# A change to a kernel

A Trainium2 kernel in Tile for eight cores. Each change is traced through the code before it is run; then its result is given, and at the end why.

## The inputs

From the reference program:

~~~python
D_MODEL = 1024
BATCH = 1
SEQ = 512
DEPTH = 1
N_META = 16
D_FF = 2816
RET_HEADS = 4
RET_DK = 256
RET_DV = 512
RET_CHUNK = 128
ATT_HEADS = 8
ATT_DH = 128
IDX_HEADS = 8
IDX_DH = 64
TOPK_MAX = 256
DSA_QBLOCK = 32
ROPE_THETA = 10000.0
EPS = 1e-6
RET_QK = RET_HEADS * RET_DK
RET_V = RET_HEADS * RET_DV
ATT_W = ATT_HEADS * ATT_DH
IDX_Q = IDX_HEADS * IDX_DH
IN_SPLITS = (RET_QK, RET_QK, RET_V, RET_V, ATT_W, ATT_W, ATT_W, IDX_Q, IDX_DH, IDX_HEADS, D_MODEL, D_MODEL)
D_IN = sum(IN_SPLITS)
kernel_name = 'hybrid_retention_dsa_macaron'
_drawn_inputs = setup_float32
def setup_float32(seed: int = 0) -> dict:
    key = jax.random.key(0)
    ks = jax.random.split(key, 16)
    f32 = jnp.float32
    def dense(k, fan_in, fan_out):
        return jax.random.normal(k, (DEPTH, fan_in, fan_out), f32) * fan_in ** -0.5
    def gain(k, shape):
        return 1.0 + 0.02 * jax.random.normal(k, shape, f32)
    return {
        'x': jax.random.normal(ks[0], (BATCH, SEQ, D_MODEL), f32),
        'meta_tokens': jax.random.normal(ks[1], (N_META, D_MODEL), f32),
        'ffn1_norm': gain(ks[2], (DEPTH, D_MODEL)),
        'ffn1_w_gate': dense(ks[3], D_MODEL, D_FF),
        'ffn1_w_up': dense(ks[4], D_MODEL, D_FF),
        'ffn1_w_down': dense(ks[5], D_FF, D_MODEL),
        'mix_norm': gain(ks[6], (DEPTH, D_MODEL)),
        'w_in': dense(ks[7], D_MODEL, D_IN),
        'w_ret_out': dense(ks[8], RET_V, D_MODEL),
        'w_att_out': dense(ks[9], ATT_W, D_MODEL),
        'w_mix_out': dense(ks[10], D_MODEL, D_MODEL),
        'ffn2_norm': gain(ks[11], (DEPTH, D_MODEL)),
        'ffn2_w_gate': dense(ks[12], D_MODEL, D_FF),
        'ffn2_w_up': dense(ks[13], D_MODEL, D_FF),
        'ffn2_w_down': dense(ks[14], D_FF, D_MODEL),
        'final_norm': gain(ks[15], (D_MODEL,)),
    }
def setup_float32(seed=0):
    import zlib
    import numpy as np
    out = dict(_drawn_inputs(seed))
    spreads = {}
    factors = {'ffn1_norm': 5.001, 'mix_norm': 3.563, 'ffn2_norm': 7.467, 'final_norm': 2.86}
    for name, (base, spread) in spreads.items():
        noise = np.random.default_rng([zlib.crc32(name.encode()), seed]).standard_normal(out[name].shape)
        drawn = base * np.exp(spread * noise) if base else spread * noise
        out[name] = __import__('jax').numpy.asarray(drawn.astype(out[name].dtype))
    for name, factor in factors.items():
        out[name] = (out[name] * factor).astype(out[name].dtype)
    return out
def setup_inputs():
    return {k: jnp.asarray(v).astype(jnp.bfloat16) for k, v in setup_float32(0).items()}
~~~

## The kernel

This version passes the check below. Parts that the changes do not touch are left out, as marked.

~~~python
import ml_dtypes
import numpy as np
import concourse.bass as bass
from concourse import mybir
from concourse.kernels.custom_comms import mesh
from concourse.kernels.custom_comms.operand import DstId, remote_transfer
from concourse.libnrt import PhysicalAddress, get_dma_mask_from_physical, logical_to_physical_core_id
BF = mybir.dt.bfloat16
HF = mybir.dt.float16
F32 = mybir.dt.float32
ALU = mybir.AluOpType
ACTF = mybir.ActivationFunctionType
AX = mybir.AxisListType
N_META = 16
SEQ = 512
T = SEQ + N_META
EPS = 1e-6
NEG = -1e30
HALVES = ((0, 256), (256, 272))
NT = (32, 34)
O_RQ, O_RK, O_RV, O_RG = 0, 1024, 2048, 4096
O_AQ, O_AK, O_AV = 6144, 7168, 8192
O_IQ, O_IK, O_IW, O_GR, O_GA = 9216, 9728, 9792, 9800, 10824
def input_shard_spec():
    c = ("core_a", "core_b", "hbm")
    return {
        "ffn1_w_gate": (None, None, c),
        "ffn1_w_up": (None, None, c),
        "ffn1_w_down": (None, c, None),
        "ffn2_w_gate": (None, None, c),
        "ffn2_w_up": (None, None, c),
        "ffn2_w_down": (None, c, None),
        "w_ret_out": (None, c, None),
    }
def _tables():
# ... lines 36 to 39 left out
    def rope(d, reps, pp):
        f = (10000.0 ** (-np.arange(0, d, 2, dtype=np.float64) / d)).astype(np.float32)
        ang = (f[:, None] * pp.astype(np.float32)[None, :]).astype(np.float64)
        return np.stack([np.tile(np.cos(ang), (reps, 1)), np.tile(np.sin(ang), (reps, 1))], 1)
# ... lines 44 to 79 left out
def kernel(tc, ins, outs):
    nc = tc.nc
    groups = [list(range(8))]
    tabs = {k: nc.inline_tensor(np.ascontiguousarray(v), name="tab_" + k) for k, v in _tables().items()}
    pid = nc.sync.partition_id()
    pidv = nc.vector.partition_id()
    pidt = nc.tensor.partition_id()
    def xchg(out, in_, stream, rearrange=None, repeat=None, sizes=None):
        mesh.tile_mesh_einops_device(
            tc, out, in_, rearrange=rearrange, repeat=repeat, sizes=sizes, replica_groups=groups, stream=stream
        )
    def swap_pair(out, in_):
# ... lines 92 to 111 left out
    ):
        def acc(shape, dt=F32, name="acc"):
            return PS.tile(shape, dt, name=name, tag="acc")
        def aux(shape, dt=F32, name="aux"):
            return PX.tile(shape, dt, name=name, tag="aux")
        def tf(shape, name):
            return TM.tile(shape, F32, name=name, tag="f", bufs=4)
        def th(shape, name, dt=HF):
            return TM.tile(shape, dt, name=name, tag="h", bufs=8)
        gate = [None]
        def raw(i):
            return getattr(i, "ins", i)
        def after(inst):
            gate[0] = raw(inst)
        def load(out, in_, eng=None):
            d = (eng or nc.sync).dma_start(out=out, in_=in_)
            if gate[0] is not None:
                tc.add_manual_dep(
                    raw(d),
                    gate[0].name,
                    mybir.DependencyInfo(mybir.DependencyClass.Sync, mybir.DependencyReason.DATA),
                    reason="pace the loads",
                )
                gate[0] = None
            return d
        mm = nc.tensor.matmul
        TT = nc.vector.tensor_tensor
        act_fn = nc.scalar.activation
        def table(name):
            nc.scalar.preload_act_table_set(name)
        LNEXP, SILU, ARS = "natural_log_exp_and_others", "silu_and_others", "abs_reciprocal_sqrt_and_small"
        bigA = S.tile([128, 2, 8, T], BF, name="bigA", tag="A")
        xT, xsq = bigA[:, 0], bigA[:, 1]
        bigB = S.tile([128, 2, 8 * T], HF, name="bigB", tag="B")
        part1 = bigB[:, 1]
        bigC = S.tile([128, 2, 8 * T], HF, name="bigC", tag="C")
        rcv1, u1 = bigC[:, 0], bigC[:, 1]
        bigD = S.tile([128, 2, 8 * T], HF, name="bigD", tag="D")
        u2 = bigD[:, 0]
        wiq = bigD[:, 1, 0:4096].bitcast(BF).rearrange("p (k f) -> p k f", k=8)
        act1 = S.tile([128, 3 * T], HF, name="act1", tag="act")
        def region(ap, hf, k=8):
            lo, n = HALVES[hf]
            return ap[:, k * lo : k * (lo + n)]
        def half(ap, hf, k=8):
            return region(ap, hf, k).rearrange("p (k t) -> p k t", k=k)
        def blocks(ap, hf):
            return region(ap, hf).rearrange("p (R k t) -> p R k t", R=8, k=8)
        with tc.manual_schedule(engines={mybir.EngineType.PE, mybir.EngineType.Activation, mybir.EngineType.SP}):
            nrm = S.tile([32, 128], BF, name="nrm")
            nc.sync.dma_start(out=nrm[0:8, :], in_=ins["ffn1_norm"][0].rearrange("(k p) -> k p", p=128))
            trib = S.tile([128, 2, 128], BF, name="trib")
            nc.scalar.dma_start(out=trib[:], in_=tabs["trib"][:])
            wg1 = W.tile([128, 8, 352], BF, name="wg1", tag="wg")
            wu1 = W.tile([128, 8, 352], BF, name="wu1", tag="wu")
            wd1 = W.tile([128, 3, 1024], BF, name="wd1", tag="wd")
            wgr = ins["ffn1_w_gate"][0].rearrange("(k p) f -> p k f", p=128)
            wur = ins["ffn1_w_up"][0].rearrange("(k p) f -> p k f", p=128)
            def load_gu(kk, eng):
                load(wg1[:, 2 * kk : 2 * kk + 2, :], wgr[:, 2 * kk : 2 * kk + 2, :], eng)
                load(wu1[:, 2 * kk : 2 * kk + 2, :], wur[:, 2 * kk : 2 * kk + 2, :], eng)
            for kk in range(4):
                nc.sync.dma_start_transpose(
                    out=xT[:, 2 * kk : 2 * kk + 2, 0:SEQ], in_=ins["x"][0][:, 256 * kk : 256 * kk + 256]
                )
            nc.sync.dma_start_transpose(out=xT[:, :, SEQ:T], in_=ins["meta_tokens"][:, :])
            for kk in range(4):
                load_gu(kk, nc.sync if kk > 1 else nc.scalar)
            def load_down(wd, src):
                load(wd[:, 0:2, :], src[0:256, :].rearrange("(j p) d -> p j d", p=128))
                load(wd[32:128, 2, :], src[256:352, :])
            eyes = S.tile([128, 2, 128], HF, name="eyes")
            load(eyes[:], tabs["eyes"][:])
            for i, nm in enumerate(("mix_norm", "ffn2_norm", "final_norm")):
                v = ins[nm] if nm == "final_norm" else ins[nm][0]
                load(nrm[8 * i + 8 : 8 * i + 16, :], v.rearrange("(k p) -> k p", p=128))
            eye16, i4 = eyes[:, 0, :], eyes[:, 1, :]
            tri, eyeb = trib[:, 0, :], trib[:, 1, :]
            nc.gpsimd.memset(wd1[0:32, 2, :], 0.0)
            load_down(wd1, ins["ffn1_w_down"][0])
            win = ins["w_in"][0].rearrange("(k p) f -> p k f", p=128)
            def load_win(name, off, n, mul=None, div=1, tag=None):
                t = W.tile([128, 8, n], BF, name=name, tag=tag or name)
                idx = off if mul is None else (pid // div if div > 1 else pid) * mul + off
                load(t[:], win[:, :, bass.ds(idx, n)] if mul is not None else win[:, :, off : off + n])
                return t
            wik = W.tile([128, 8, 2, 64], BF, name="wik")
            load(wik[:, :, 0, :], win[:, :, O_IK : O_IK + 64])
            load(wik[:, :, 1, :], win[:, :, O_IK : O_IK + 64])
            rot = S.tile([128, 2, 128], HF, name="rot")
            load(rot[:], tabs["rot"][:])
            ctab = {
                "att": S.tile([128, 2, T], HF, name="c_att", tag="c_att"),
                "ret": S.tile([128, 2, T], BF, name="c_ret", tag="c_ret"),
            }
            cown = S.tile([128, 2, 64], HF, name="cown")
            load(cown[:], tabs["idx_own"][bass.ds(pid, 1)].rearrange("o p c t -> (o p) c t"))
            wak = load_win("wak", O_AK, 128, 128)
            load(ctab["att"][:], tabs["att"][:])
            wiw = load_win("wiw", O_IW, 8)
            load(wiq, win[:, :, O_IQ : O_IQ + 512])
            onesb = S.tile([128, 128], BF, name="onesb")
            nc.gpsimd.memset(onesb[:], 1.0)
            epst = S.tile([128, 1], F32, name="epst")
            nc.vector.memset(epst[:], EPS)
            gT = S.tile([128, 32], F32, name="gT")
            def gains(i):
                return gT[:, 8 * i : 8 * i + 8]
            def gain_b(i, n):
                return gains(i).unsqueeze(2).to_broadcast([128, 8, n])
            zb = S.tile([128, 512], BF, name="zb")
            nc.vector.memset(zb[:], 0.0)
            def warm(n):
                wps = aux([128, 512], name="warm")
                for _ in range(n):
                    mm(wps[:], lhsT=onesb[:], rhs=zb[:], start=True, stop=True, skip_group_check=True)
            pg = aux([128, 8], BF)
            nc.tensor.transpose(pg[:], nrm[0:8, :], eyeb[0:8, 0:8])
            warm(6)
            nc.vector.tensor_copy(out=gT[:, 0:8], in_=pg[:])
            def rsqrt_act(out, in_, scale):
                act_fn(out=out, in_=in_, func=ACTF.Abs_reciprocal_sqrt, scale=scale, bias=epst[0 : out.shape[0], :])
            table(ARS)
            u1b = half(u1, 1)
            for k in range(8):
                g = gT[:, k : k + 1]
                nc.vector.tensor_scalar(out=half(u1, 0)[:, k, :], in0=xT[:, k, 0:256], scalar1=g, scalar2=None, op0=ALU.mult)
                nc.vector.tensor_scalar(
                    out=u1b[:, k, :].rearrange("p (S t) -> p S t", S=8)[:, :, 0:32],
                    in0=xT[:, k, 256:512].rearrange("p (S t) -> p S t", S=8), scalar1=g, scalar2=None, op0=ALU.mult,
                )
                if k < 7:
                    act_fn(out=xsq[:, k, 0:SEQ], in_=xT[:, k, 0:SEQ], func=ACTF.Square)
                else:
                    TT(out=xsq[:, k, 0:SEQ], in0=xT[:, k, 0:SEQ], in1=xT[:, k, 0:SEQ], op=ALU.mult)
            act_fn(out=xsq[:, :, SEQ:T], in_=xT[:, :, SEQ:T], func=ACTF.Square)
            for j in range(2):
                TT(
                    out=u1b[:].rearrange("p k (S t) -> p k S t", S=8)[:, :, :, 32 + j],
                    in0=xT[:, :, SEQ:T].rearrange("p k (S t) -> p k S t", S=8)[:, :, :, j], in1=gain_b(0, 8), op=ALU.mult,
                )
            r1 = S.tile([128, T], HF, name="r1")
            r1b = r1[:, 256:T].rearrange("p (S t) -> p S t", S=8)
            ss1 = [aux([128, 272], name=f"ss1{hf}") for hf in range(2)]
            def ss_mm(k):
                for hf, (lo, n) in enumerate(HALVES):
                    mm(ss1[hf][:, 0:n], lhsT=onesb[:], rhs=xsq[:, k, lo : lo + n], start=k == 0, stop=k == 7)
            xown = S.tile([128, 8 * 66], BF, name="xown")
            xo = [xown[:, 0:256].rearrange("p (k t) -> p k t", k=8), xown[:, 256:528].rearrange("p (k t) -> p k t", k=8)]
            nc.vector.tensor_copy(out=xo[0], in_=xT[:, :, bass.ds(pidv * 32, 32)])
            nc.vector.tensor_copy(out=xo[1][:, :, 0:32], in_=xT[:, :, bass.ds(pidv * 32 + 256, 32)])
            nc.vector.tensor_copy(out=xo[1][:, :, 32:34], in_=xT[:, :, bass.ds(pidv * 2 + SEQ, 2)])
            fcols = ((0, 128), (128, 128), (224, 128))
            def gate_up(j, u, wg, wu, n, post, first=acc):
                f0, fn = fcols[j]
                pp = []
                for w in (wg, wu):
                    a = first([128, 272], name="gu")
                    first = acc
                    for k in range(8):
                        last = mm(a[:, 0:n], lhsT=w[:, k, f0 : f0 + fn], rhs=u(k), start=k == 0, stop=k == 7)
                    pp.append(a)
                post(pp[0][:, 0:n], pp[1][:, 0:n])
                return last
            def swiglu(g, u, dst, dt):
                s = th([128, 272], "gs", dt)
                n = g.shape[1]
                act_fn(out=s[:, 0:n], in_=g, func=ACTF.Silu)
                TT(out=dst, in0=s[:, 0:n], in1=u, op=ALU.mult)
            def swiglu1(g, u, dst, r):
                t, s = th([128, 272], "gr"), th([128, 272], "gs")
                n = g.shape[1]
                TT(out=t[:, 0:n], in0=g, in1=r, op=ALU.mult)
                act_fn(out=s[:, 0:n], in_=t[:, 0:n], func=ACTF.Silu)
                TT(out=s[:, 0:n], in0=s[:, 0:n], in1=r, op=ALU.mult)
                TT(out=dst, in0=s[:, 0:n], in1=u, op=ALU.mult)
            def down(ds, wd, act, dst, n, scale):
                for d in ds:
                    a = acc([128, 272], name="dn")
                    for j in range(3):
                        mm(a[:, 0:n], lhsT=wd[:, j, d * 128 : d * 128 + 128], rhs=act[:, j, :], start=j == 0, stop=j == 2)
                    src = a[:, 0:n].rearrange("p (S t) -> p S t", S=8)
                    if d % 2 == 0:
                        last = nc.scalar.mul(out=dst[:, :, d, :], in_=src, mul=scale)
                    else:
                        last = nc.vector.tensor_scalar(out=dst[:, :, d, :], in0=src, scalar1=scale, scalar2=None, op0=ALU.mult)
                return last
            def gu1(j, first=acc):
                dst = half(act1[:], 1, 3)[:, j, :]
                return gate_up(
                    j, lambda k: u1b[:, k, :], wg1, wu1, 272, lambda g, u: swiglu1(g, u, dst, r1[:, 256:T]), first
                )
            def down1(hf, ds):
                return down(ds, wd1, half(act1[:], hf, 3), blocks(part1, hf), HALVES[hf][1], 0.5)
            def e1(hf):
                xchg(
                    region(rcv1, hf).rearrange("p (R f) -> p R f", R=8), region(part1, hf).rearrange("p (S f) -> p S f", S=8),
                    f"e1{hf}", rearrange="R p S f -> S p R f",
                )
            h1own = S.tile([128, 8, 64], F32, name="h1own")
            uown = S.tile([128, 8, 2, 64], HF, name="uown", tag="uown")
            u2o = S.tile([128, 8 * 66], HF, name="u2o")
            def reduce1(hf):
                n = 8 * NT[hf]
                hp = acc([128, 8, NT[hf]], name="hp")
                flat = hp[:].rearrange("p k t -> p (k t)")
                mm(flat, lhsT=eyeb, rhs=xo[hf].rearrange("p k t -> p (k t)"), start=True, stop=False)
                rv = region(rcv1, hf).rearrange("p (R f) -> p R f", R=8)
                for r in range(8):
                    last = mm(flat, lhsT=eye16, rhs=rv[:, r, :], start=False, stop=r == 7)
                hsq = th([128, 8, NT[hf]], "hsq", BF)
                act_fn(out=hsq[:], in_=hp[:], func=ACTF.Square)
                hg = tf([128, 8, NT[hf]], "hg")
                TT(out=hg[:], in0=hp[:], in1=gain_b(1, NT[hf]), op=ALU.mult)
                return hp, hsq, hg, last
            def finish1(hf, st):
                hp, hsq, hg, _ = st
                nt = NT[hf]
                ps = aux([128, 34], name="ss2")
                for k in range(8):
                    mm(ps[:, 0:nt], lhsT=onesb[:], rhs=hsq[:, k, :], start=k == 0, stop=k == 7)
                r2 = TM.tile([128, 1, 34], F32, name="r2", tag="r2", bufs=2)
                rsqrt_act(r2[:, 0, 0:nt], ps[:, 0:nt], 1.0 / 1024)
                uo = u2o[:, 0:256] if hf == 0 else u2o[:, 256:528]
                o = uo.rearrange("p (k t) -> p k t", k=8)
                TT(out=o, in0=hg[:], in1=r2[:, :, 0:nt].to_broadcast([128, 8, nt]), op=ALU.mult)
                xchg(region(u2, hf).rearrange("p (R f) -> p R f", R=8), uo, f"e2{hf}", repeat="R p f -> S p R f")
                for b in range(2):
                    nc.vector.tensor_copy(out=uown[:, :, b, hf * 32 : hf * 32 + 32], in_=o[:, :, 0:32])
                nc.scalar.copy(out=h1own[:, :, hf * 32 : hf * 32 + 32], in_=hp[:, :, 0:32])
            gua = [[acc([128, 256], name="gua") for _ in range(2)] for _ in range(3)]
            for k in range(8):
                for j, (f0, fn) in enumerate(fcols):
                    for w, a in zip((wg1, wu1), gua[j]):
                        mm(a[:], lhsT=w[:, k, f0 : f0 + fn], rhs=half(u1, 0)[:, k, :], start=k == 0, stop=k == 7)
                if k in (5, 7):
                    for kk in range(k - 5, k - 1) if k == 5 else range(4, 8):
                        ss_mm(kk)
            rsqrt_act(r1[:, 0:256], ss1[0][:, 0:256], 1.0 / 1024)
            rsqrt_act(r1b[:, :, 0:32], ss1[1][:, 0:256].rearrange("p (S t) -> p S t", S=8), 1.0 / 1024)
            rsqrt_act(r1b[:, :, 32:34], ss1[1][:, 256:272].rearrange("p (S t) -> p S t", S=8), 1.0 / 1024)
            table(SILU)
            for j in range(3):
                swiglu1(gua[j][0][:], gua[j][1][:], half(act1[:], 0, 3)[:, j, :], r1[:, 0:256])
            pg2 = aux([128, 32], BF)
            nc.tensor.transpose(pg2[:], nrm[:], eyeb[0:32, 0:32])
            nc.vector.tensor_copy(out=gT[:, 8:32], in_=pg2[:, 8:32])
            wao = S.tile([128, 8, 1024], BF, name="wao", tag="A")
            def load4(w, nm, qs):
                for q in qs:
                    sl = slice(2 * q, 2 * q + 2)
                    load(w[:, sl, :], ins[nm][0].rearrange("(k p) d -> p k d", p=128)[:, sl, :])
            after(gu1(0, aux))
            load4(wao, "w_att_out", range(2))
            down1(0, range(8))
            e1(0)
            m1 = gu1(1)
            after(m1)
            wv = W.tile([128, 8, 384], BF, name="wv")
            load(wv[:, :, 0:256], win[:, :, bass.ds(pid * 256 + O_RV, 256)])
            load(wv[:, :, 256:384], win[:, :, bass.ds(pid * 128 + O_AV, 128)])
            waq = load_win("waq", O_AQ, 128, 128)
            gu1(2)
            table(ARS)
            st0 = reduce1(0)
            down1(1, range(2))
            finish1(0, st0)
            down1(1, range(2, 8))
            e1(1)
            def u2c(hf, k, meta=False):
                v = blocks(u2, hf)[:, :, k, :]
                return v if meta or hf == 0 else v[:, :, 0:32]
            pend = []
            def flush():
                q = pend[:]
                pend.clear()
                for f in q:
                    f()
            def proj(w, hf, meta=False, name="pj"):
                a = acc([128, 272], name=name)
                n = 272 if meta and hf else 256
                for k in range(8):
                    last = mm(a[:, 0:n], lhsT=w(k), rhs=u2c(hf, k, meta), start=k == 0, stop=k == 7)
                proj.last = last
                flush()
                return a[:, 0:n]
            def tabv(ap, hf, meta):
                if hf == 0:
                    return ap[:, 0:256].rearrange("p (R t) -> p R t", R=8)
                v = ap[:, 256:528].rearrange("p (R t) -> p R t", R=8)
                return v if meta else v[:, :, 0:32]
            def b3(ap):
                return ap.rearrange("p (R t) -> p R t", R=8)
            def evac16(a):
                n = a.shape[1]
                x = th([128, 272], "x16")
                nc.scalar.copy(out=x[:, 0:n], in_=a)
                return x[:, 0:n]
            def rope_rot(out, x16, cos, sin, ridx, mout=None):
                n = x16.shape[1]
                def go():
                    p = aux([128, 272], name="rotp")
                    mm(p[:, 0:n], lhsT=rot[:, ridx, :], rhs=x16, start=True, stop=True)
                    t1, t2 = th([128, 272], "rt1"), th([128, 272], "rt2")
                    TT(out=b3(t1[:, 0:n]), in0=b3(x16), in1=cos, op=ALU.mult)
                    TT(out=b3(t2[:, 0:n]), in0=b3(p[:, 0:n]), in1=sin, op=ALU.mult)
                    if mout is None:
                        TT(out=out, in0=t1[:, 0:n], in1=t2[:, 0:n], op=ALU.add)
                    else:
                        for o, sl in ((out, slice(0, 32)), (mout, slice(32, 34))):
                            TT(out=b3(o), in0=b3(t1[:, 0:n])[:, :, sl], in1=b3(t2[:, 0:n])[:, :, sl], op=ALU.add)
                pend.append(go)
            ikown = S.tile([128, 64], HF, name="ikown")
            ikall = S.tile([128, 8, 64], HF, name="ikall", tag="ikT")
            kv = S.tile([128, 512 + 656], HF, name="kv", tag="kv")
            nc.gpsimd.memset(kv[:, 1040:1168], 0.0)
            aqT = S.tile([128, SEQ], HF, name="aqT")
            vR = S.tile([128, 4, 256], BF, name="vR")
            vRm = S.tile([16, 256], BF, name="vRm")
            def do_ak(hf):
                a = proj(lambda k: wak[:, k, :], hf, meta=True)
                ct = ctab["att"]
                o = 512 * hf
                rope_rot(
                    kv[:, o : o + 256], evac16(a), tabv(ct[:, 0, :], hf, True), tabv(ct[:, 1, :], hf, True), 0,
                    mout=kv[:, 768:784] if hf else None,
                )
            def natural(hf):
# ... lines 440 to 454 left out
            def do_v(hf, mid=None):
                un = uns[hf] if hf in uns else natural(hf)
                for t in range(2):
                    a = acc([128, 384], name="pv")
# ... lines 459 to 461 left out
                    if mid is not None:
                        mid()
                        mid = None
                    o = (256 if hf == 0 else 784) + 128 * t
                    nc.scalar.copy(out=kv[:, o : o + 128], in_=a[:, 256:384])
                    nc.scalar.copy(out=vR[:, 2 * hf + t, :], in_=a[:, 0:256])
# ... lines 468 to 473 left out
            def do_aq(hf):
                a = proj(lambda k: waq[:, k, :], hf)
                ct = ctab["att"]
                lo = HALVES[hf][0]
                rope_rot(aqT[:, lo : lo + 256], evac16(a), tabv(ct[:, 0, :], hf, False), tabv(ct[:, 1, :], hf, False), 0)
            qkb = S.tile([128, 2, 2, T], BF, name="qkb", tag="c_idx")
            qk = qkb[:, 0]
            def do_rqk(w, dst, hf, meta):
                lo = HALVES[hf][0]
                xx = []
                for m in range(2):
                    a = proj(lambda k: w[:, k, m * 128 : m * 128 + 128], hf, meta=meta)
                    n = a.shape[1]
                    x = th([128, 272], f"xr{m}", BF)
                    nc.scalar.copy(out=x[:, 0:n], in_=a)
                    xx.append(b3(x[:, 0:n]))
                c = tabv(ctab["ret"][:, 0, :], hf, meta)
                s = tabv(ctab["ret"][:, 1, :], hf, meta)
                t = [b3(th([128, 272], f"xt{i}", BF)[:, 0:n]) for i in range(4)]
                nc.vector.tensor_tensor(out=t[1], in0=xx[1], in1=s, op=ALU.mult)
                nc.vector.tensor_tensor(out=t[3], in0=xx[0], in1=s, op=ALU.mult)
# ... lines 495 to 502 left out
            rgT = S.tile([128, 2, SEQ], BF, name="rgT", tag="rgT")
            gt = S.tile([128, 2, SEQ], BF, name="gt")
            def do_rg(hf):
                lo = HALVES[hf][0]
                for m in range(2):
                    a = proj(lambda k: wrg[:, k, m * 128 : m * 128 + 128], hf)
                    act_fn(out=rgT[:, m, lo : lo + 256], in_=a, func=ACTF.Silu)
            def do_gates(hf):
                lo = HALVES[hf][0]
                for m in range(2):
                    a = proj(lambda k: wgt[:, k, m, :], hf)
                    act_fn(out=gt[:, m, lo : lo + 256], in_=a, func=ACTF.Tanh, scale=0.5)
            kvall = S.tile([128, 8 * 1168], HF, name="kvall", tag="C")
            kvh = [kvall[:, 0:4096].rearrange("p (R f) -> p R f", R=8), kvall[:, 4096:9344].rearrange("p (R f) -> p R f", R=8)]
            qown = S.tile([128, 8, 2, 32], HF, name="qown")
            gown = S.tile([128, 8, 4, 32], BF, name="gown")
            iqT = S.tile([128, 4, 2, 64], HF, name="iqT")
            nc.gpsimd.memset(iqT[:], 0.0)
            dgw = S.tile([128, 4, 128], HF, name="dgw", tag="dgw")
            iqs = {}
            def iq_a():
# ... lines 524 to 527 left out
                for k in range(8):
                    mm(pq[:, 4, :], lhsT=wik[:, k, :, :], rhs=uown[:, k, 0, :], start=k == 0, stop=k == 7)
                iqr = th([128, 5, 64], "iqr")
                nc.scalar.copy(out=iqr[:], in_=pq[:])
                pw = aux([128, 8], name="pw")
                for k in range(8):
                    mm(pw[:], lhsT=uown[:, k, :, :].rearrange("p b t -> p (b t)"), rhs=wiw[:, k, :], start=k == 0, stop=k == 7)
                wsel = S.tile([128, 4], F32, name="wsel")
# ... lines 536 to 542 left out
                def go():
# ... lines 544 to 547 left out
                    )
                    it1, it2 = th([128, 5, 64], "it1"), th([128, 5, 64], "it2")
                    TT(out=it1[:], in0=iqr[:], in1=cown[:, 0:1, :].to_broadcast([128, 5, 64]), op=ALU.mult)
                    TT(out=it2[:], in0=pq2[:], in1=cown[:, 1:2, :].to_broadcast([128, 5, 64]), op=ALU.mult)
# ... lines 552 to 558 left out
            def score_pair(m, sms_):
                sm = acc([128, SEQ], name="sm")
                mm(sm[:], lhsT=iqT[:, m, :, :].rearrange("p b t -> p (b t)"), rhs=ikall[:].rearrange("p R (h t) -> p h R t", h=2), start=True, stop=True)
                rl = th([128, SEQ], "rl")
                act_fn(out=rl[:], in_=sm[:], func=ACTF.Relu)
                sms_.append(rl)
            def combine(m, rl):
                if m == 0:
                    sc[0] = acc([128, SEQ], name="sc")
                mm(sc[0][:], lhsT=dgw[:, m, :], rhs=rl[:], start=m == 0, stop=m == 3)
            msk = S.tile([128, SEQ], F32, name="msk")
            def topk():
                sfull = S.tile([128, SEQ], F32, name="sfull", tag="sfull")
                TT(out=sfull[:], in0=sc[0][:], in1=mask[:], op=ALU.add)
                wk = [S.tile([128, 256], F32, name=f"wk{i}") for i in range(2)]
                nc.vector.tensor_copy(out=wk[0][0:64, :], in_=sfull[0:64, 0:256])
                nc.vector.tensor_copy(out=wk[0][64:128, :], in_=sfull[64:128, 256:512])
                tops = S.tile([128, 16, 8], F32, name="tops")
# ... lines 577 to 581 left out
                tb = S.tile([64, 128], F32, name="tb")
                nc.vector.tensor_copy(out=tb[:], in_=tops[64:128, :, :].rearrange("p a b -> p (a b)"))
                thr = S.tile([128, 1], F32, name="thr")
                tmx = S.tile([64, 128], F32, name="tmx")
# ... lines 586 to 593 left out
            mask = S.tile([128, SEQ], F32, name="mask", tag="mask")
            load(mask[:], tabs["mask"][bass.ds(pid, 1)].rearrange("o p k -> (o p) k"))
            wqk = W.tile([128, 8, 256], BF, name="wqk", tag="wg")
# ... lines 597 to 608 left out
            wgt = W.tile([128, 8, 2, 128], BF, name="wgt")
            load(wgt[:, :, 0, :], win[:, :, bass.ds(pid * 128 + O_GR, 128)])
            load(wgt[:, :, 1, :], win[:, :, bass.ds(pid * 128 + O_GA, 128)])
            kdec = S.tile([128, 5], F32, name="kdec")
            load(kdec[:], tabs["kdec"][bass.ds(pid // 2, 1)].rearrange("o p c -> (o p) c"))
            tdec = S.tile([64, 8], F32, name="tdec")
            load(tdec[:], tabs["tdec"][bass.ds(pid, 1)].rearrange("o p c -> (o p) c"))
            wro = W.tile([128, 2, 1024], BF, name="wro", tag="wd")
            load(wro[:], ins["w_ret_out"][0].rearrange("(j p) d -> p j d", p=128))
            load4(wao, "w_att_out", range(2, 4))
            wmx = S.tile([128, 8, 1024], BF, name="wmx", tag="B")
            wg2 = W.tile([128, 8, 352], BF, name="wg2", tag="wg")
            wu2 = W.tile([128, 8, 352], BF, name="wu2", tag="wu")
            for w, nm in ((wg2, "ffn2_w_gate"), (wu2, "ffn2_w_up")):
                for q in range(2):
                    sl = slice(4 * q, 4 * q + 4)
                    load(w[:, sl, :], ins[nm][0].rearrange("(k p) f -> p k f", p=128)[:, sl, :])
            uns[1] = natural(1)
            rls = []
# ... lines 628 to 633 left out
            xchg(
                qown[:], aqT[:].rearrange("p (h f) -> p h f", h=2), "qx", rearrange="R p h (S t) -> S p R h t",
                sizes=dict(S=8, t=32),
            )
            combine(0, rls[0])
# ... lines 639 to 649 left out
            sTm = S.tile([16, SEQ], BF, name="sTm")
            yg = S.tile([128, 2, 4, 8, 16], BF, name="yg", tag="yg")
            ysq = S.tile([128, 2, 4, 8, 16], BF, name="ysq", tag="ysq")
            part5 = S.tile([128, 4, 1024], BF, name="part5", tag="P")
            rcv5 = S.tile([64, 8, 1024], BF, name="rcv5", tag="D")
            slot = (pidt % 2, 1 - pidt % 2)
            def kq(o, m, lo, hi):
                return qkb[:, bass.ds(slot[o], 1), m, lo:hi].rearrange("p o t -> p (o t)")
            def ret_scores():
                for jt in range(4):
# ... lines 660 to 663 left out
                    st = S.tile([128, SEQ - q0], BF, name=f"sT{jt}")
# ... lines 665 to 671 left out
            def ret_y(m):
                y = acc([128, SEQ], name="yret")
                for jt in range(4):
                    mm(y[:, jt * 128 : SEQ], lhsT=vR[:, jt, m * 128 : m * 128 + 128], rhs=sT[jt][:], start=jt == 0, stop=False)
                mm(y[:], lhsT=vRm[:, m * 128 : m * 128 + 128], rhs=sTm[:], start=False, stop=True)
                perm = lambda ap, h: ap[:, 256 * h : 256 * h + 256].rearrange("p (S j a) -> p S j a", S=8, j=2)
                operm = lambda ap, h: ap[:, m, 2 * h : 2 * h + 2].rearrange("p j S a -> p S j a")
                yc = th([128, SEQ], "yc", BF)
                nc.scalar.copy(out=yc[:], in_=y[:])
                for h in range(2):
                    act_fn(out=operm(ysq, h), in_=perm(y[:], h), func=ACTF.Square)
                    TT(out=operm(yg, h), in0=perm(yc[:], h), in1=perm(rgT[:, m, :], h), op=ALU.mult)
            s5 = S.tile([128, 4, 1], F32, name="s5")
            r5 = S.tile([64, 8, 1], F32, name="r5")
            def ret_sums():
                ps5 = aux([128, 4], name="ps5")
                for i in range(4):
                    for m in range(2):
                        mm(
                            ps5[:, i : i + 1], lhsT=ysq[:, m, i].rearrange("p S a -> p (S a)"), rhs=onesb[:, 0:1],
                            start=m == 0, stop=m == 1, skip_group_check=True,
                        )
                nc.vector.tensor_copy(out=s5[:, :, 0], in_=ps5[:])
                xchg(r5[:], s5[:], "s5", rearrange="R (S a) i d -> S (i a) R d", sizes=dict(S=8, a=16))
            def ret_out(i, dve):
                for h in range(2):
                    a = acc([128, 512], name="ro")
                    for m in range(2):
                        mm(
                            a[:], lhsT=yg[:, m, i].rearrange("p S a -> p (S a)"), rhs=wro[:, m, h * 512 : h * 512 + 512],
                            start=m == 0, stop=m == 1,
                        )
                    if dve[h]:
                        nc.vector.tensor_copy(out=part5[:, i, h * 512 : h * 512 + 512], in_=a[:])
                    else:
                        nc.scalar.copy(out=part5[:, i, h * 512 : h * 512 + 512], in_=a[:])
            def ret_send():
                xchg(rcv5[:], part5[:], "r5", rearrange="R (S a) i d -> S (i a) R d", sizes=dict(S=8, a=16))
            def q_of(h):
                return qown[:, h, :, :].rearrange("p h t -> p (h t)")
            sc_att = 128.0 ** -0.5
            mx = S.tile([128, 4], F32, name="mx")
            nmx = S.tile([128, 4], F32, name="nmx")
            rsum = S.tile([128, 4], F32, name="rsum")
            rinv = S.tile([128, 4], F32, name="rinv")
# ... lines 717 to 734 left out
            def att_exp(m):
                pe = th([128, T], "pe")
                act_fn(
                    out=pe[:], in_=sms[m][:], func=ACTF.Exp, scale=sc_att, bias=nmx[:, m : m + 1],
                    accum_out=rsum[:, m : m + 1],
                )
                nc.vector.reciprocal(out=rinv[:, m : m + 1], in_=rsum[:, m : m + 1])
                dg = TM.tile([128, 128], HF, name="dg", tag="dg", bufs=4)
                nc.vector.tensor_scalar(out=dg[:], in0=eye16, scalar1=rinv[:, m : m + 1], scalar2=None, op0=ALU.mult)
                pes.append(pe)
                dgs.append(dg)
            def att_pt(m):
# ... lines 747 to 751 left out
                mm(ptm[:], lhsT=pe[:, SEQ:T], rhs=dg[:], start=True, stop=True)
                pts = th([128, 4, 128], "pts")
                if m % 2:
                    nc.scalar.copy(out=pts[:], in_=pt[:])
                else:
                    nc.vector.tensor_copy(out=pts[:], in_=pt[:])
                ptms = TM.tile([16, 128], HF, name="ptms", tag="ptms", bufs=4)
                nc.scalar.copy(out=ptms[:], in_=ptm[:])
                ptss.append((pts, ptms))
            def att_pv(m):
# ... lines 762 to 765 left out
                for b in range(2):
                    h = 2 * m + b
                    for kt in range(4):
                        o = (256 if kt < 2 else 272) + 128 * (kt % 2)
                        mm(
                            py[:, h, :], lhsT=kvh[kt // 2][:, h, o : o + 128], rhs=pts[:, kt, b * 64 : b * 64 + 64],
# ... lines 772 to 777 left out
            sst = S.tile([64, 4], F32, name="sst")
            rst = S.tile([64, 4, 1], F32, name="rst")
            dr = S.tile([64, 4, 64], BF, name="dr")
            pyx = {}
            ya = S.tile([128, 8, 64], BF, name="ya", tag="dgw")
            mg1 = S.tile([128, 8, 64], F32, name="mg1", tag="c_ret")
            mg2 = S.tile([128, 8, 64], F32, name="mg2", tag="sfull")
            mg = S.tile([128, 8, 64], BF, name="mg", tag="ikT")
            def ret_norm():
                r5v = r5[:].rearrange("p (h b) o -> p h (b o)", b=2)
                TT(out=sst[:], in0=r5v[:, :, 0], in1=r5v[:, :, 1], op=ALU.add)
                TT(out=sst[:], in0=sst[:], in1=tdec[:, 4:8], op=ALU.mult)
                t = S.tile([64, 4], F32, name="lnt")
                act_fn(out=t[:], in_=sst[:], func=ACTF.Ln, bias=epst[0:64, :])
                act_fn(out=rst[:, :, 0], in_=t[:], func=ACTF.Exp, scale=-0.5)
                TT(out=rst[:, :, 0], in0=rst[:, :, 0], in1=tdec[:, 0:4], op=ALU.mult)
                TT(
                    out=dr[:], in0=eyeb[0:64, 0:64].unsqueeze(1).to_broadcast([64, 4, 64]),
                    in1=rst[:].to_broadcast([64, 4, 64]), op=ALU.mult,
                )
            def ret_sum():
                pyx["r"] = [acc([128, 4, 64], name="pyr") for _ in range(2)]
                for d in range(8):
                    for r in range(8):
                        mm(
                            pyx["r"][d // 4][:, d % 4, :], lhsT=rcv5[:, r, d * 128 : d * 128 + 128], rhs=dr[:, r // 2, :],
                            start=r == 0, stop=r == 7, skip_group_check=True,
                        )
            def att_out(m):
                nc.vector.tensor_copy(out=ya[:, 2 * m : 2 * m + 2, :], in_=pyy[0][:, 2 * m : 2 * m + 2, :])
                def go():
                    if m == 0:
                        pyx["a"] = acc([128, 8, 64], name="pya")
                    for k in (2 * m, 2 * m + 1):
                        for d in range(8):
                            mm(
                                pyx["a"][:, d, :], lhsT=wao[:, k, d * 128 : d * 128 + 128], rhs=ya[:, k, :],
                                start=k == 0 and d == 0, stop=k == 7, skip_group_check=True,
                            )
                return go
# ... lines 818 to 824 left out
            xchg(
                gown[:], gt[:].rearrange("p g (h f) -> p (g h) f", h=2), "gx", rearrange="R p q (S t) -> S p R q t",
                sizes=dict(S=8, t=32),
            )
            pmeta = aux([128, 4, 16], name="pmeta")
# ... lines 830 to 834 left out
            sms = [S.tile([128, T], F32, name=f"sms{i}", tag=("c_idx", "c_att", "uown", "kT")[i]) for i in range(4)]
            for m in range(4):
                nc.scalar.copy(out=sms[m][:, SEQ:T], in_=pmeta[:, m, :])
            m0 = S.tile([128, 4], F32, name="m0")
# ... lines 839 to 853 left out
            wd2 = W.tile([128, 3, 1024], BF, name="wd2", tag="wd")
            nc.gpsimd.memset(wd2[0:32, 2, :], 0.0)
            load_down(wd2, ins["ffn2_w_down"][0])
            att_pt(0)
            att_exp(3)
# ... lines 859 to 869 left out
            o1()
            att_pv(3)
            o3 = att_out(3)
            o2()
            o3()
            table(ARS)
            ret_sum()
            pm = acc([128, 8, 64], name="pm")
            for q in range(4):
                ks = slice(2 * q, 2 * q + 2)
                nc.vector.scalar_tensor_tensor(
                    out=mg2[:, ks], in0=gown[:, ks, 2:4, :].rearrange("p k h t -> p k (h t)"), scalar=1.0,
                    in1=pyx["a"][:, ks], op0=ALU.add, op1=ALU.mult,
                )
            for q in range(4):
                ks = slice(2 * q, 2 * q + 2)
                nc.vector.scalar_tensor_tensor(
                    out=mg1[:, ks], in0=gown[:, ks, 0:2, :].rearrange("p k h t -> p k (h t)"), scalar=1.0,
                    in1=pyx["r"][q // 2][:, 2 * (q % 2) : 2 * (q % 2) + 2], op0=ALU.add, op1=ALU.mult,
                )
                TT(out=mg[:, ks], in0=mg1[:, ks], in1=mg2[:, ks], op=ALU.add)
                for k in range(2 * q, 2 * q + 2):
                    for d in range(8):
                        mm(
                            pm[:, d, :], lhsT=wmx[:, k, d * 128 : d * 128 + 128], rhs=mg[:, k, :],
                            start=k == 0 and d == 0, stop=k == 7, skip_group_check=True,
                        )
            PIECES = ((0, 16), (32, 32), (16, 16))
            h2 = S.tile([128, 8, 64], F32, name="h2", tag="rgT")
            sizes = [64 * n for _, n in PIECES]
            u3 = [S.tile([128, f], BF, name=f"u3_{i}", tag=t) for i, (f, t) in enumerate(zip(sizes, ("r1", "P", "qT")))]
            act2 = S.tile([128, 3 * 512], BF, name="act2", tag="act")
            part7 = [S.tile([128, f], BF, name=f"part7_{i}", tag=t) for i, (f, t) in enumerate(zip(sizes, ("yg", "C", "ysq")))]
            rcv7 = [S.tile([128, f], BF, name=f"rcv7_{i}", tag=t) for i, (f, t) in enumerate(zip(sizes, ("c_ret", "A", "sfull")))]
            base = [0, 16, 48]
            def piece(ap, i, per):
                b, n = base[i], PIECES[i][1]
                return ap[:, per * b : per * (b + n)]
            def send_u3(i):
                o, n = PIECES[i]
                sl = slice(o, o + n)
                nc.vector.scalar_tensor_tensor(
                    out=h2[:, :, sl], in0=pm[:, :, sl], scalar=0.5, in1=h1own[:, :, sl], op0=ALU.mult, op1=ALU.add
                )
                h2q = th([128, 8, n], "h2q", BF)
                act_fn(out=h2q[:], in_=h2[:, :, sl], func=ACTF.Square)
                h2g = tf([128, 8, n], "h2g")
                TT(out=h2g[:], in0=h2[:, :, sl], in1=gain_b(2, n), op=ALU.mult)
                warm(3)
                ps3 = aux([128, n], name="ps3")
                for k in range(8):
                    mm(ps3[:], lhsT=onesb[:], rhs=h2q[:, k, :], start=k == 0, stop=k == 7)
                r3 = TM.tile([128, 1, n], F32, name="r3", tag="r2", bufs=2)
                rsqrt_act(r3[:, 0, :], ps3[:], 1.0 / 1024)
                u3o = TM.tile([128, 8, n], BF, name="u3o", tag="u3o", bufs=3)
                TT(out=u3o[:], in0=h2g[:], in1=r3[:].to_broadcast([128, 8, n]), op=ALU.mult)
                xchg(
                    u3[i][:].rearrange("p (R f) -> p R f", R=8), u3o[:].rearrange("p k t -> p (k t)"), f"u3{i}",
                    repeat="R p f -> S p R f",
                )
            for i in range(3):
                send_u3(i)
            table(SILU)
            warm(2)
            def gu2(i, j):
                n = PIECES[i][1]
                v = u3[i][:].rearrange("p (R k t) -> p R k t", R=8, k=8)
                a = piece(act2[:], i, 24).rearrange("p (j t) -> p j t", j=3)
                return gate_up(j, lambda k: v[:, :, k, :], wg2, wu2, 8 * n, lambda g, u: swiglu(g, u, a[:, j, :], BF))
            def down2(i, ds):
                n = PIECES[i][1]
                a = piece(act2[:], i, 24).rearrange("p (j t) -> p j t", j=3)
                return down(ds, wd2, a, part7[i][:].rearrange("p (S k t) -> p S k t", S=8, k=8), 8 * n, 1.0)
            def e7(i):
                r = lambda ap: ap.rearrange("p (S f) -> p S f", S=8)
                xchg(r(rcv7[i][:]), r(part7[i][:]), f"e7{i}", rearrange="R p S f -> S p R f")
            def reduce2(i):
# ... lines 947 to 950 left out
                for r in range(8):
                    mm(z[:].rearrange("p k t -> p (k t)"), lhsT=eyeb, rhs=rv[:, r, :], start=r == 0, stop=r == 7)
                h3 = tf([128, 8, n], "h3")
                nc.vector.scalar_tensor_tensor(out=h3[:], in0=z[:], scalar=0.5, in1=h2[:, :, sl], op0=ALU.mult, op1=ALU.add)
                h3q = th([128, 8, n], "h3q", BF)
                act_fn(out=h3q[:], in_=h3[:], func=ACTF.Square)
                h3g = tf([128, 8, n], "h3g")
                TT(out=h3g[:], in0=h3[:], in1=gain_b(3, n), op=ALU.mult)
                return h3q, h3g
            def finish2(i, st):
# ... lines 961 to 963 left out
                for k in range(8):
                    mm(pz[:], lhsT=onesb[:], rhs=h3q[:, k, :], start=k == 0, stop=k == 7)
                rz = TM.tile([128, 1, n], F32, name="rz", tag="r2", bufs=2)
                rsqrt_act(rz[:, 0, :], pz[:], 1.0 / 1024)
                yb = th([128, 2, n, 4], "yb", BF)
                TT(
                    out=yb[:].rearrange("p h t j -> p j h t"), in0=h3g[:].rearrange("p (j h) t -> p j h t", h=2),
# ... lines 971 to 973 left out
            def send_y(i, yb):
# ... lines 975 to 981 left out
                yo = TM.tile([4 * n, 256], BF, name="yo", tag="yo", bufs=2)
                send_y.last = nc.vector.tensor_copy(out=yo[:], in_=yt[:])
                yall = S.tile([4 * n, 8, 256], BF, name=f"yall{i}")
                xchg(yall[:], yo[:], f"y8{i}", repeat="R p f -> S p R f")
                return yall
            def store(i, yall):
                o, n = PIECES[i]
                ov = outs[0][0].rearrange("(h R t) (j d) -> h R (t j) d", h=2, R=8, j=4)[o // 32]
                a = 4 * (o % 32)
                load(ov[:, a : a + 4 * n, :].rearrange("R q d -> q R d"), yall[:])
# ... lines 992 to 1012 left out
            a1 = send_y(1, y1)
            warm(2)
            s2 = reduce2(2)
            y2 = finish2(2, s2)
# ... lines 1017 to 1021 left out
~~~

## The check

Each version is built for the chip and then run in the instruction-level simulator with its race detector on. The run must end, and the outputs must be finite and agree with the reference within bounds. A version can fail by a data race, a semaphore race, a deadlock, NaN or inf, wrong values, a read of memory that it has not written, or a refusal by the build. The simulator fills memory that was never written with NaN and refuses most reads of bytes that still belong to an earlier tile. Tile gives a tile its slot at its first write; tiles of one tag take their slots in the order in which the code first writes them, while other ready work may be reordered; a deadlock over slots is found when the kernel is built.

## Change 1, to the kernel above

~~~diff
--- before.py
+++ after.py
@@ -159,7 +159,7 @@
             return region(ap, hf).rearrange("p (R k t) -> p R k t", R=8, k=8)
         with tc.manual_schedule(engines={mybir.EngineType.PE, mybir.EngineType.Activation, mybir.EngineType.SP}):
             nrm = S.tile([32, 128], BF, name="nrm")
-            nc.sync.dma_start(out=nrm[0:8, :], in_=ins["ffn1_norm"][0].rearrange("(k p) -> k p", p=128))
+            nc.scalar.dma_start(out=nrm[0:8, :], in_=ins["ffn1_norm"][0].rearrange("(k p) -> k p", p=128))
             trib = S.tile([128, 2, 128], BF, name="trib")
             nc.scalar.dma_start(out=trib[:], in_=tabs["trib"][:])
             wg1 = W.tile([128, 8, 352], BF, name="wg1", tag="wg")
@@ -176,7 +176,7 @@
                 )
             nc.sync.dma_start_transpose(out=xT[:, :, SEQ:T], in_=ins["meta_tokens"][:, :])
             for kk in range(4):
-                load_gu(kk, nc.sync if kk > 1 else nc.scalar)
+                load_gu(kk, nc.sync if kk else nc.scalar)
             def load_down(wd, src):
                 load(wd[:, 0:2, :], src[0:256, :].rearrange("(j p) d -> p j d", p=128))
                 load(wd[32:128, 2, :], src[256:352, :])
@@ -211,7 +211,7 @@
             wiw = load_win("wiw", O_IW, 8)
             load(wiq, win[:, :, O_IQ : O_IQ + 512])
             onesb = S.tile([128, 128], BF, name="onesb")
-            nc.gpsimd.memset(onesb[:], 1.0)
+            nc.vector.memset(onesb[:], 1.0)
             epst = S.tile([128, 1], F32, name="epst")
             nc.vector.memset(epst[:], EPS)
             gT = S.tile([128, 32], F32, name="gT")
@@ -226,8 +226,9 @@
                 for _ in range(n):
                     mm(wps[:], lhsT=onesb[:], rhs=zb[:], start=True, stop=True, skip_group_check=True)
             pg = aux([128, 8], BF)
+            warm(4)
             nc.tensor.transpose(pg[:], nrm[0:8, :], eyeb[0:8, 0:8])
-            warm(6)
+            warm(3)
             nc.vector.tensor_copy(out=gT[:, 0:8], in_=pg[:])
             def rsqrt_act(out, in_, scale):
                 act_fn(out=out, in_=in_, func=ACTF.Abs_reciprocal_sqrt, scale=scale, bias=epst[0 : out.shape[0], :])
@@ -250,7 +251,7 @@
                     out=u1b[:].rearrange("p k (S t) -> p k S t", S=8)[:, :, :, 32 + j],
                     in0=xT[:, :, SEQ:T].rearrange("p k (S t) -> p k S t", S=8)[:, :, :, j], in1=gain_b(0, 8), op=ALU.mult,
                 )
-            r1 = S.tile([128, T], HF, name="r1")
+            r1 = S.tile([128, T], F32, name="r1")
             r1b = r1[:, 256:T].rearrange("p (S t) -> p S t", S=8)
             ss1 = [aux([128, 272], name=f"ss1{hf}") for hf in range(2)]
             def ss_mm(k):
@@ -279,7 +280,7 @@
                 act_fn(out=s[:, 0:n], in_=g, func=ACTF.Silu)
                 TT(out=dst, in0=s[:, 0:n], in1=u, op=ALU.mult)
             def swiglu1(g, u, dst, r):
-                t, s = th([128, 272], "gr"), th([128, 272], "gs")
+                t, s = tf([128, 272], "gr"), tf([128, 272], "gs")
                 n = g.shape[1]
                 TT(out=t[:, 0:n], in0=g, in1=r, op=ALU.mult)
                 act_fn(out=s[:, 0:n], in_=t[:, 0:n], func=ACTF.Silu)
@@ -344,8 +345,11 @@
                 for j, (f0, fn) in enumerate(fcols):
                     for w, a in zip((wg1, wu1), gua[j]):
                         mm(a[:], lhsT=w[:, k, f0 : f0 + fn], rhs=half(u1, 0)[:, k, :], start=k == 0, stop=k == 7)
-                if k in (5, 7):
-                    for kk in range(k - 5, k - 1) if k == 5 else range(4, 8):
+                if k == 1:
+                    for kk in range(4):
+                        ss_mm(kk)
+                if k == 3:
+                    for kk in range(4, 8):
                         ss_mm(kk)
             rsqrt_act(r1[:, 0:256], ss1[0][:, 0:256], 1.0 / 1024)
             rsqrt_act(r1b[:, :, 0:32], ss1[1][:, 0:256].rearrange("p (S t) -> p S t", S=8), 1.0 / 1024)
@@ -897,7 +901,7 @@
             PIECES = ((0, 16), (32, 32), (16, 16))
             h2 = S.tile([128, 8, 64], F32, name="h2", tag="rgT")
             sizes = [64 * n for _, n in PIECES]
-            u3 = [S.tile([128, f], BF, name=f"u3_{i}", tag=t) for i, (f, t) in enumerate(zip(sizes, ("r1", "P", "qT")))]
+            u3 = [S.tile([128, f], BF, name=f"u3_{i}", tag=t) for i, (f, t) in enumerate(zip(sizes, ("u3_0", "P", "qT")))]
             act2 = S.tile([128, 3 * 512], BF, name="act2", tag="act")
             part7 = [S.tile([128, f], BF, name=f"part7_{i}", tag=t) for i, (f, t) in enumerate(zip(sizes, ("yg", "C", "ysq")))]
             rcv7 = [S.tile([128, f], BF, name=f"rcv7_{i}", tag=t) for i, (f, t) in enumerate(zip(sizes, ("c_ret", "A", "sfull")))]
~~~

### Trace

**1. The diff, hunk by hunk.**
- `nrm[0:8, :]` is loaded from the ACT queue instead of SP.
- `load_gu(1, ...)` moves from the ACT queue to SP (`wg1`, `wu1` chunks 2:4).
- `onesb` is set to 1.0 by the Vector engine instead of GpSimd.
- `warm(4)` goes before the `pg` transpose, and `warm(3)` replaces `warm(6)` after it (tag "aux").
- `r1` becomes F32, in tag "r1".
- `swiglu1` takes `t`, `s` from `tf` (tag "f", 4 slots, F32) instead of `th` (tag "h", 8 slots).
- The sums of squares are issued after k=1 and k=3 instead of k=5 and k=7.
- `u3[0]` moves from tag "r1" to a new tag "u3_0".

**2. The DMA queues.** Could the `pg` transpose read `nrm` before its load lands, now that another queue carries it? `nc.tensor.transpose(pg[:], nrm[0:8, :], ...)` reads exactly the bytes that the ACT load writes, and Tile derives a completion wait from that access. Rows 8:32 are still loaded by `load(nrm[8 * i + 8 : ...])` for i=0..2, disjoint from 0:8, and `pg2` reads all 32 rows afterwards.

For `load_gu`, kk=0 is on ACT and kk=1,2,3 on SP. Each call writes `2 * kk : 2 * kk + 2`, so 0:2, 2:4, 4:6 and 6:8 are all still covered. `gate[0]` is None at these calls, so no pacing edge moves. All `dma_start_transpose` calls stay on `nc.sync`. The Trainium skill's DMA page warns only of two transposing streams and says that a transpose beside ordinary DMAs needs nothing. This closes.

**3. `onesb` on the Vector engine.** The operand is an SBUF bf16 tile with constant 1.0, a legal memset for that engine. The first reader becomes `warm(4)`, with `zb` as the other operand. Both memsets come earlier in the code and need no input. Vector work may be reordered, but these memsets wait for nothing from PE, so PE's wait for them cannot close a cycle.

**4. The aux slots around `pg`.** `pg` is requested before `warm(4)` but written after it. Does that order deadlock? Slots go by first write: the first `warm` tile, then `pg`, then the second `warm` tile. The pool lines are left out, but `ss1` keeps two aux tiles live at once in the passing kernel, so at least two slots exist.

With two: the first warm takes slot 0 and `pg` slot 1. The second warm takes slot 0 once the four matmuls are done; they are its only accessors and precede it on PE. `ss1[0]` then takes slot 1 after `tensor_copy(out=gT[:, 0:8], in_=pg[:])`, and `ss1[1]` takes slot 0. The copy waits only for the transpose, which PE has already issued. No cycle forms. The transpose writes a different tile from the warms, hence a different bank, so the second warm does not overwrite `pg` before the copy.

**5. The moved sums.** First trips: k=0 and k=1 each issue six `gua` matmuls; then kk=0..3 issue eight into `ss1[0]`, `ss1[1]`. After k=3, kk=4..7 follow. After k=7 there is nothing more. `start=k == 0, stop=k == 7` inside `ss_mm` refers to its own argument, so each bank sees one start at 0, adds 1..6 and a stop at 7; all eight are issued once.

Could the interleaving clear another group's bits? The six `gua` tiles and two `ss1` tiles are separate PSUM tiles. The skill's PSUM page says a start clears a whole bank × quadrant, so separate banks keep the eight open groups apart; eight tiles fill eight banks.

Could PE stall for ever at k=1? `ss_mm` for hf=1 reads columns 256:528, including `xsq[:, :, SEQ:T]`, written by the last ACT Square. The ACT stream before it has only DMA issues, a table load and Squares of `xT`. `xsq[:, 7]` comes from a Vector product of `xT`. None needs a `gua` result. The wait may cost time but ends.

**6. `r1` in F32.** Writers: `r1[:, 0:256]`, then `r1b` at 0:32 and 32:34 of each of eight groups of 34. 256 + 8 × 34 = 528, so every column is written before `r1[:, 256:T]` is read. The products take `g` from PSUM F32 and `r` from SBUF F32: one PSUM input, which is allowed. The in-place product has two SBUF inputs, both starting at partition 0. Precision rises.

**7. The "f" slots.** Could four slots lock where eight served? First writes in the first batch are t0, s0, t1, s1, t2, s2. t2 can take t0's slot, whose release needs only the ACT Silu for j=0. s2 can take s0's slot, whose release needs the Vector product into `dst`, whose other operand `u` is the finished `gua` tile. Neither waits for t2 or s2. In the middle, `gu1(0)` to `gu1(2)` reuse pairs the same way.

After the last pair, `hg` in `reduce1(0)` can take the slot of `gu1(1)`'s `t`, freed by that Silu, which is earlier on ACT. `hg` is freed by the `TT(out=o, ...)` in `finish1`. The chain always points backward. Size: 272 × 4 = 1088 bytes, the same as `hg` at 8 × 34 × 4, so this tag does not grow.

**8. `u3[0]` in its own tag.** Who writes it before `gate_up` reads `v[:, :, k, :]`? The `xchg` for `u30` fills 8 × 128 = 1024 elements with `repeat="R p f -> S p R f"`. `u3[0]` keeps its shape and now has no earlier owner, so an arriving block cannot meet old `r1` bytes. `yall{i}` and `qown` also have their own slots and are filled by `xchg`.

**9. Space.** Tag "r1" held max(1056, 2048) = 2048 bytes; now "r1" holds 2112 and "u3_0" 2048, a growth of 2112. Does it fit? A rough sum of the printed tiles, assuming one buffer per S and W tag, is about 152,100 + 33,900 + 17,700 = 203,700 before and 205,900 after, against about 208 KiB. Pool buffers and tiles in left-out lines (`natural`, `topk`, `wrg`) are unseen, so the total cannot be formed and no printed line shows an overflow. It stays the open risk.

**10. Weighing.** The wait chains, slots, banks and coverage all close. The riskiest new access is PE reading `xsq` after only two `gua` trips; it closes on the `act_fn(... func=ACTF.Square)` and `TT` lines that depend on `xT` alone. The residual doubt is 2112 more bytes of SBUF. The forecast is a pass.

Verdict before the run: it passes the check (chance of passing: 85 in 100).

### Result

The version passed the check.

## Why change 1 passed

A near version deadlocked:

~~~text
concourse.bass_interp.DeadlockException: Deadlock detected!
Tile kvall_544 (needed by I-657, InstRemoteDMABroadcastHostgenTriggerAnt from custom_comms/mesh.py::135) is waiting for a slot of tag 'C' of pool 's' (bufs=1); all of that tag's slots are held by bigC_117.
Tile warm_251 (needed by I-252, InstMatmult from kernel.py::227) is waiting for a slot of tag 'aux' of pool 'psx' (bufs=2); all of that tag's slots are held by ss10_213, ss11_214.
If the tiles on a line above must be live at the same time, raise bufs= for their tag or give some of them another tag.
[cut]
~~~

From that version to this one:

~~~diff
--- before.py
+++ after.py
@@ -347,8 +347,6 @@
                         mm(a[:], lhsT=w[:, k, f0 : f0 + fn], rhs=half(u1, 0)[:, k, :], start=k == 0, stop=k == 7)
                 if k == 1:
-                    warm(2)
                     for kk in range(4):
                         ss_mm(kk)
-                    warm(2)
                 if k == 3:
                     for kk in range(4, 8):
~~~

The place that could most easily break is the pair of "aux" slots. The message gives that tag `bufs=2`, and `ss1` takes both once `ss_mm(0)` writes its two tiles. They stay held until the `rsqrt_act` lines have read them, and those reads need `ss_mm(4)` to `ss_mm(7)`.

In this version the block under `if k == 1:` holds only the `ss_mm` loop, and the only other PE work before the last sums is `gua` matmuls in tag "acc". The next aux tile, `pg2`, is first written after the reads. So nothing asks for a third slot while the two are held.

The near version put `warm(2)` on both sides of that loop. The message says `warm_251` waits for a slot of 'aux' held by `ss10_213, ss11_214`. This is the second `warm(2)`, since the first is written before `ss1` holds anything. PE is in the `tc.manual_schedule` list, so the later sums, which would free the slots, stand behind that matmul. The rule is in the message and the code. The `kvall` line is likely a consequence: `bigC` carries `u1` and `rcv1`, whose later readers never get issued.

The aux users around `pg` come before `ss1` is written, and all the rest come after `pg2`.

On a chip. No chip run of this version is shown, and a pass in the simulator leaves that open.

The trace in hindsight. Steps 4 and 5 decided it: the slot order warm, `pg`, warm, `ss1[0]`, `ss1[1]`, and sums that wait only for `xT` work. The message confirms step 4's two slots. One statement is false, and it does not bear on the result. Step 2 says that the skill's DMA page "warns only of two transposing streams", but that page also warns of a DMA transpose in flight beside remote writes; the change moves neither the transposes nor the sends in the code. Step 9's 205,900 does not follow from its own figures, since 203,700 + 2112 = 205,812.

The gap is coverage: step 5 counts eight banks, but does not ask which aux tile is next requested while `ss1` holds both slots; step 10 ranks the `xsq` read as riskiest instead. Recounts agree: 2112 bytes of growth, 1088 for tag "f", 528 columns, 1024 elements in `u3[0]`.

Step 9's rough sum rests on an assumption about buffers and on left-out lines. The run settles its doubt about space, and the f-slot chain of step 7.

To carry over. When accumulation tiles are first written earlier on a manually ordered engine, list every other tile of their tag first written between that write and their last read, and compare with `bufs`. One filler matmul too many in that span can stand in front of the work that frees the slot.
